# A change to a kernel

A Trainium2 kernel in Tile. Each change is traced through the code before it is run; then its result is given, and at the end why.

## The inputs

From the reference program:

~~~python
D_MODEL = 1024
BATCH = 1
SEQ = 512
DEPTH = 2
GRID_W = 64
CTX_LEN = 256
HEAD_DIM = 64
GROUP_W = D_MODEL // 4
N_HEADS = GROUP_W // HEAD_DIM
N_KV_HEADS = N_HEADS // 2
GQ = N_HEADS // N_KV_HEADS
KV_W = N_KV_HEADS * HEAD_DIM
IN_W = 5 * GROUP_W + 2 * (GROUP_W + 2 * KV_W)
SHORT_CONV = 3
CONF_CONV = 31
WINDOW = 128
Q_BLOCK = 128
N_EXPERTS = 16
EXPERT_FF = D_MODEL
CAPACITY_FACTOR = 2
ROPE_THETA = 10000.0
EPS = 1e-6
DEPTH_2 = 1
ROPE_THETA_2 = 500000.0
D_FF = 2816
MLA_HEADS = 8
MLA_Q_RANK = 256
MLA_KV_RANK = 128
MLA_NOPE = 64
MLA_ROPE = 32
MLA_V = 64
MLA_WIDTH = MLA_HEADS * MLA_V
DIFF_HEADS = 4
DIFF_HEAD_DIM = 64
DIFF_ROT = DIFF_HEAD_DIM // 4
DIFF_WIDTH = DIFF_HEADS * 2 * DIFF_HEAD_DIM
IN_SPLITS = (MLA_Q_RANK, MLA_KV_RANK, MLA_ROPE, DIFF_WIDTH, DIFF_WIDTH, DIFF_WIDTH, D_MODEL, D_MODEL)
IN_COLS = sum(IN_SPLITS)
_first_inputs = second_inputs
_narrow_inputs = second_inputs
_drawn_inputs = setup_inputs
def setup_inputs(seed=0):
    out = dict(first_inputs(seed))
    for name, value in second_inputs(seed + 1).items():
        if name != "x":
            out[name + "_2"] = value
    return out
def setup_inputs(seed=0):
    import zlib
    import numpy as np
    out = dict(_drawn_inputs(seed))
    spreads = {}
    factors = {'sink': 8.0,
     'q_norm_g': 8.0,
     'k_norm_g': 8.0,
     'diff_lam_q2_2': 7.208,
     'diff_lam_k2_2': 7.208}
    for name, (base, spread) in spreads.items():
        noise = np.random.default_rng([zlib.crc32(name.encode()), seed]).standard_normal(out[name].shape)
        drawn = base * np.exp(spread * noise) if base else spread * noise
        out[name] = __import__('jax').numpy.asarray(drawn.astype(out[name].dtype))
    for name, factor in factors.items():
        out[name] = (out[name] * factor).astype(out[name].dtype)
    return out
~~~

## The kernel

This version passes the check below. Parts that the changes do not touch are left out, as marked.

~~~python
from contextlib import ExitStack
import concourse.bass as bass
import concourse.tile as tile
from concourse import mybir
F32 = mybir.dt.float32
F32R = mybir.dt.float32r
BF = mybir.dt.bfloat16
I32 = mybir.dt.int32
U32 = mybir.dt.uint32
AF = mybir.ActivationFunctionType
ALU = mybir.AluOpType
AX = mybir.AxisListType
PSUM = bass.MemoryType.PSUM
DRAM = bass.MemoryType.DRAM
D = 1024
S = 512
C = 256
NX = 4
NC = 2
EPS = 1e-6
NW = 6
NW2 = 7
NEG = -1.0e30
TWO_PI = 6.283185307179586
LAM_INIT = 0.8 - 0.6
PI_PARTS = (6.28125, 0.0019350051879882812, 3.0199159819e-07)
PV = {}
# ... lines 28 to 35 left out
NPV = _n
CT = {}
# ... lines 38 to 44 left out
NCT = _n
RV = {}
# ... lines 47 to 50 left out
NRV = _n
def MARK(_):
    pass
class Kern:
    def __init__(self, tc, ctx, a):
        self.tc, self.nc, self.a = tc, tc.nc, a
        nc = self.nc
        self.const = ctx.enter_context(tc.tile_pool(name="const", bufs=1))
        self.xy = ctx.enter_context(tc.tile_pool(name="xy", bufs=2))
        self.wp = ctx.enter_context(tc.tile_pool(name="wp", bufs=NW))
        self.smp = ctx.enter_context(tc.tile_pool(name="smp", bufs=3))
        self.wx = None
        self.psa = ctx.enter_context(tc.tile_pool(name="psa", bufs=2, space=PSUM))
        self.psd = ctx.enter_context(tc.tile_pool(name="psd", bufs=2, space=PSUM))
        self.psb = ctx.enter_context(tc.tile_pool(name="psb", bufs=2, space=PSUM))
        self.dram = ctx.enter_context(tc.tile_pool(name="dram", bufs=1, space=DRAM))
# ... lines 67 to 72 left out
        self.cap = 2
        self.evn = 0
        self.load_consts()
    def nm(self, s):
        self.n += 1
        return f"{s}{self.n}"
    def phase(self, **pools):
        es = ExitStack()
        for name, bufs in pools.items():
            setattr(self, name, es.enter_context(self.tc.tile_pool(name=self.nm(name), bufs=bufs)))
        return es
    def w8(self, shape, dt=F32, s="w", pool=None):
        return (pool or self.wp).tile([128] + list(shape), dt, name=self.nm(s), tag="w")
    def one(self, pool, shape, dt=F32, s="o", bufs=None):
        return pool.tile([128] + list(shape), dt, name=self.nm(s), tag=s, bufs=bufs)
    def t2(self, shape=(512,), dt=F32, s="t"):
        return self.t2p.tile([128] + list(shape), dt, name=self.nm(s), tag="t2")
    def p3(self, shape=(768,), dt=F32, s="p"):
        return self.p3p.tile([128] + list(shape), dt, name=self.nm(s), tag="p3")
    def sm(self, w, tag, dt=F32, bufs=None):
        return self.smp.tile([128, w], dt, name=self.nm(tag), tag=tag, bufs=bufs)
    def pa(self, shape=(512,)):
        return self.psa.tile([128] + list(shape), F32, name=self.nm("pa"), tag="pa")
    def pd(self, shape=(512,)):
        return self.psd.tile([128] + list(shape), F32, name=self.nm("pd"), tag="pd")
    def pb(self, shape=(1024,)):
        return self.psb.tile([128] + list(shape), F32, name=self.nm("pb"), tag="pb")
    def load_consts(self):
        nc, a, const = self.nc, self.a, self.const
        self.pv = const.tile([128, NPV], F32, name="pv")
        nc.scalar.dma_start(out=self.pv, in_=a["pv"])
        self.ct = const.tile([128, NCT], F32, name="ct")
        nc.scalar.dma_start(out=self.ct, in_=a["cst"])
        self.rv = const.tile([128, NRV], F32, name="rv")
        nc.gpsimd.dma_start(out=self.rv, in_=a["rowv"].to_broadcast([128, NRV]))
        self.ident = self.ctv("ident")
        self.identb = const.tile([128, 128], BF, name="identb")
        nc.vector.tensor_copy(self.identb, self.ident)
        self.mgt = const.tile([128, 128], BF, name="mgtb")
        nc.vector.tensor_copy(self.mgt, self.ctv("mgt"))
        self.mlt = const.tile([128, 128], BF, name="mltb")
        nc.vector.tensor_copy(self.mlt, self.ctv("mlt"))
        self.junk = const.tile([128, 1024], BF, name="junk")
    def pvv(self, name, i0=0, n=None):
        o, w = PV[name]
        n = w - i0 if n is None else n
        return self.pv[:, o + i0:o + i0 + n]
    def ctv(self, name):
        o, w = CT[name]
        return self.ct[:, o:o + w]
    def rvv(self, name, i0=0, n=None):
        o, w = RV[name]
        n = w - i0 if n is None else n
        return self.rv[:, o + i0:o + i0 + n]
    def issue(self):
        shape, ap, kind = self.entries[self.nissued]
        pool = self.wp
        if kind == "x" and self.wx is not None and (self.nissued - self.w0) % (NW + NW2) >= NW:
            pool = self.wx
        t = self.w8(shape, pool=pool)
        self.nc.sync.dma_start(out=t, in_=ap)
        self.ring.append(t)
        self.nissued += 1
    def pump(self):
        while self.nissued < len(self.entries) and self.nissued - self.nfree < self.cap:
            if self.cap > NW and self.entries[self.nissued][2] != "x":
                break
            self.issue()
    def take(self):
        if not self.ring:
            self.issue()
        self.ntaken += 1
        return self.ring.pop(0)
    def rel(self, n):
        self.nfree += n
        self.pump()
    def take_hl(self, pool=None):
        nc = self.nc
        w = self.take()
        shape = list(w.shape[1:])
        hi = self.w8(shape, F32R, "wh", pool)
        lo = self.w8(shape, F32R, "wl", pool)
        n = shape[0] // 2
        for i, s in enumerate((slice(0, n), slice(n, None)) if n else (slice(None),)):
            nc.scalar.copy(hi[:, s], w[:, s])
            (nc.gpsimd if i else nc.vector).tensor_tensor(lo[:, s], w[:, s], hi[:, s].bitcast(F32), op=ALU.subtract)
        self.rel(1)
        return hi, lo
    def rsqrt(self, v, w):
        nc = self.nc
        y = self.sm(w, f"rsy{w}")
        t = self.sm(w, f"rst{w}")
        nc.vector.tensor_scalar(t.bitcast(I32), v.bitcast(I32), 1, None, op0=ALU.logical_shift_right)
        nc.vector.tensor_scalar(y.bitcast(I32), t.bitcast(I32), -1.0, float(0x5F3759DF),
                                op0=ALU.mult, op1=ALU.add)
        for _ in range(3):
            nc.vector.scalar_tensor_tensor(t, y, -0.5, v, op0=ALU.mult, op1=ALU.mult)
            nc.vector.tensor_tensor(t, t, y, op=ALU.mult)
            nc.vector.scalar_tensor_tensor(y, t, 1.5, y, op0=ALU.add, op1=ALU.mult)
        return y
    def rms_scale(self, src, nt):
        nc = self.nc
        ss = self.sm(nt, f"ss{nt}")
        for t in range(nt):
            nc.scalar.activation(out=self.junk, in_=src(t), func=AF.Square, accum_out=ss[:, t:t + 1])
        v = self.sm(nt, f"v{nt}")
        nc.vector.tensor_scalar(v, ss, 1.0 / D, EPS, op0=ALU.mult, op1=ALU.add)
        return self.rsqrt(v, nt)
    def split(self, src, hi, lo, eng=None):
        nc = self.nc
        nc.scalar.copy(hi, src)
        (eng or nc.gpsimd).tensor_tensor(lo, src, hi.bitcast(F32), op=ALU.subtract)
    def evac(self, out, in_):
        self.evn += 1
        if self.evn % 2:
            self.nc.scalar.copy(out, in_)
        else:
            self.nc.vector.tensor_copy(out, in_)
    def mm3(self, ps, l, r, first, last):
        nc = self.nc
        nc.tensor.matmul(ps, lhsT=l[0], rhs=r[0], start=first, stop=False)
        nc.tensor.matmul(ps, lhsT=l[0], rhs=r[1], start=False, stop=False)
        nc.tensor.matmul(ps, lhsT=l[1], rhs=r[0], start=False, stop=last)
    def norm_T(self, xs, nt, acol, bcol, hi, lo):
        nc = self.nc
        n = nt * 128
# ... lines 199 to 208 left out
    def mods_steps(self, rounds):
        nc = self.nc
        for l, r in rounds:
# ... lines 212 to 233 left out
            yield
    def mod(self, l, m, i):
        return self.mods[l][:, m, i * 8:(i + 1) * 8]
    def affine(self, l, m, which):
        a = self.const.tile([128, 8], F32, name=self.nm("aff"))
        self.nc.vector.scalar_tensor_tensor(a, self.mod(l, m, 3 * which + 1), 1.0,
                                            self.pvv("n2" if which else "n1", l * 8, 8),
                                            op0=ALU.add, op1=ALU.mult)
        return a
    def row_bcast(self, vec, out, halves=None):
        nc = self.nc
        for h in range(2):
            ps = self.pa()
            for j in range(4):
                k = 4 * h + j
                nc.tensor.matmul(ps[:, j * 128:(j + 1) * 128], lhsT=vec[:, k:k + 1].to_broadcast([128, 128]),
                                 rhs=self.ident, start=True, stop=True)
            self.evac(out[:, h * 512:(h + 1) * 512], ps)
    def dense_entries(self, name, l, n0, n1, shape):
        for i in range(n0, n1):
            src = self.a[name][l, i] if l is not None else self.a[name][i]
            if len(shape) == 2:
                src = src.rearrange("p (a b) -> p a b", a=shape[0])
            self.entries.append((list(shape), src, "d"))
    def ada_entry(self, l, r, k):
        self.entries.append(([2048], self.a["ada_w"][l * D + k * 128:l * D + (k + 1) * 128, r * 2048:(r + 1) * 2048], "a"))
    def expert_entries(self, l):
        for e in range(16):
            for nm in ("w_gate", "w_up", "w_down"):
                for q in range(4):
                    r0 = (l * 16 + e) * D + q * 256
                    self.entries.append(([2, 1024], self.a[nm][r0:r0 + 256, :].rearrange("(k p) f -> p k f", p=128), "x"))
# ... lines 266 to 283 left out
        def ffn(i):
            for f0, nf in ((0, 6), (6, 5)):
                for p in range(f0, f0 + nf):
                    self.dense_entries(f"f{i}g", None, p, p + 1, (8, 256))
                    self.dense_entries(f"f{i}u", None, p, p + 1, (8, 256))
                for h in range(2):
                    for q in range(3):
                        n = 4 if f0 == 0 or q < 2 else 2
                        r = (2 * f0 + 4 * q) * 128
                        self.entries.append(([n, 512], self.a[f"f{i}d"][r:r + n * 128, h * 512:(h + 1) * 512]
                                             .rearrange("(k p) f -> p k f", p=128), "d"))
# ... lines 295 to 305 left out
    def load_x(self, src, srcc):
        nc = self.nc
        if src is not None:
            self.x = [self.xy.tile([128, 2, 1024], F32, name=self.nm("x"), tag="xy") for _ in range(2)]
            for t in range(4):
                nc.scalar.dma_start(out=self.xt(t), in_=src[t * 128:(t + 1) * 128, :])
        if srcc is not None:
            self.xc = self.xy.tile([128, 2, 1024], F32, name=self.nm("xc"), tag="xyc", bufs=1)
            for t in range(2):
                nc.scalar.dma_start(out=self.ct_(t), in_=srcc[t * 128:(t + 1) * 128, :])
    def xt(self, t):
        return self.x[t // 2][:, t % 2]
    def ct_(self, t):
        return self.xc[:, t]
    def first_block(self):
        nc, a = self.nc, self.a
        self.load_x(a["x"], a["ctx"])
        self.sT = self.const.tile([128, 8, 32], F32, name="sT")
        nc.gpsimd.memset(self.sT, 0.0)
        nc.scalar.activation(out=self.sT[:, :, 0:2], in_=self.pvv("c").rearrange("p (k m) -> p k m", m=2), func=AF.Silu)
        self.mods = [self.const.tile([128, 2, 48], F32, name=f"mods{l}") for l in range(2)]
        self.pump()
        self.rope_angles()
        es = self.phase(t2p=4)
        for _ in self.mods_steps([(0, 0)]):
            pass
        es.close()
        for l in range(2):
            self.layer(l)
    def layer(self, l):
        nc = self.nc
        last = l == 1
        T = [(0, NX, self.xt), (1, NC, self.ct_)]
        es = self.phase(t2p=7, p3p=3, cu=1)
        ea = self.phase(att=1)
        eh = self.phase(hp=1)
        MARK("norm")
        hT = []
        for m, nt, src in T:
            A = self.affine(l, m, 0)
            B = self.mod(l, m, 0)
            r = self.rms_scale(src, nt)
            for t in range(nt):
                nc.vector.tensor_scalar(src(t), src(t), r[:, t:t + 1], None, op0=ALU.mult)
            n = nt * 128
            hi = self.one(self.hp, (8, n), F32R, f"hh{m}")
            lo = self.one(self.hp, (8, n), F32R, f"hl{m}")
            sel = lambda t: (lambda k: t[:, k])
            self.norm_T(src, nt, lambda k: A[:, k:k + 1], lambda k: B[:, k:k + 1], sel(hi), sel(lo))
            hT.append((sel(hi), sel(lo)))
        yT = [self.xy.tile([128, 4, 512], F32, name=self.nm("y"), tag="xy") for _ in range(2)]
        y = [lambda k: yT[k // 4][:, k % 4]]
        if not last:
            ycT = self.xy.tile([128, 8, 256], F32, name=self.nm("yc"), tag="xyc", bufs=1)
            y.append(lambda k: ycT[:, k])
        kq = self.qkv_group(l, hT, last)
        ep = self.phase(ptp=2)
        self.attn_window(l, kq, y[0])
        self.attn_global(l, kq, y[0])
        if not last:
            self.attn_ctx(l, kq, y[1])
        self.conv_group(l, hT, y, last)
        ep.close()
        eh.close()
        ea.close()
        T = T[:1] if last else T
        eo = self.phase(yo=1, wo=4)
        self.out_proj(l, y, T)
        eo.close()
        es.close()
        self.moe(l, T)
    def conv_group(self, l, hT, y, last):
        MARK("conv_group")
        nc = self.nc
        sets = [(0, 512)] if last else [(0, 512), (1, 256)]
        hb = self.sm(62, "hb")
        nc.vector.tensor_scalar(hb, self.pvv("cwb", l * 62, 62), 0.5, None, op0=ALU.mult)
        def two(w, m, n):
            out = []
            for q in range(2):
                pp = self.pd()
                for k in range(8):
                    self.mm3(pp[:, :n], [t[:, k, q * 128:(q + 1) * 128] for t in w],
                             [h(k) for h in hT[m]], k == 0, k == 7)
                out.append(pp)
            return out
        for ch in range(2):
            w = self.take_hl()
            for m, n in sets:
                pv, pg = two(w, m, n)
                th = self.t2((n,))
                nc.scalar.activation(out=th, in_=pg[:, :n], func=AF.Tanh, scale=0.5)
                u = self.t2((n,), s="u")
                nc.vector.scalar_tensor_tensor(u, th, 1.0, pv[:, :n], op0=ALU.add, op1=ALU.mult)
# ... lines 400 to 452 left out
    def qkv_group(self, l, hT, last):
# ... lines 454 to 458 left out
        V = self.one(self.att, (6, 2, 128), s="V")
        W = [self.take_hl() for _ in range(2)]
# ... lines 461 to 467 left out
        for kind in range(2):
            if kind == 1:
                W = [self.take_hl() for _ in range(2)]
# ... lines 471 to 537 left out
    def soft(self, ps, n, scale, sink=None, lam=None, pool=None):
        nc = self.nc
        mx = self.sm(2, "mx")
        for g in range(2):
            nc.vector.reduce_max(out=mx[:, g:g + 1], in_=ps[g][:, :n], axis=AX.X)
        ng = self.sm(2, "ng")
# ... lines 544 to 548 left out
        sm = self.sm(2, "sum")
        P = []
        for g in range(2):
            p = pool.tile([128, 512], F32, name=self.nm("P"), tag="p2") if pool else self.p3((768,), s="P")
# ... lines 553 to 560 left out
        rs = self.sm(2, "rs")
        nc.vector.reciprocal(out=rs, in_=sm)
# ... lines 563 to 574 left out
    def pT(self, P, n):
        nc = self.nc
        kc = n // 128
        PT = self.ptp.tile([128, kc, 256], F32, name=self.nm("PT"), tag="PT")
# ... lines 579 to 587 left out
    def pv_out(self, V, kind, PTs, kts, dst):
        nc = self.nc
        po = self.pa()
        kc = len(kts)
        for c in range(kc):
            for kv in range(2):
                nc.tensor.matmul(po[64 * kv:64 * kv + 64, 0:256], lhsT=V[:, kts[c], kind, kv * 64:(kv + 1) * 64],
                                 rhs=PTs[kv][:, c, :], start=(c == 0), stop=(c == kc - 1))
        for g in range(2):
            self.evac(dst(g), po[:, g * 128:(g + 1) * 128])
    def attn_window(self, l, kq, y):
        MARK("attn_window")
        nc = self.nc
        qT, _, kT, V = kq
        for n in range(4):
            lo, hi = max(0, n - 1), min(3, n + 1)
            nl = hi - lo + 1
            nk = 256 + nl * 128
            PTs = []
            for kv in range(2):
                ps = []
                for g in range(2):
                    p = self.pb()
                    q = qT[64 * g:64 * g + 64, 0, kv, n * 128:(n + 1) * 128]
                    k = kT[0][64 * g:64 * g + 64, kv, :]
                    nc.tensor.matmul(p[:, 0:256], lhsT=q, rhs=k[:, 512:768], start=True, stop=True)
                    for c in range(nl):
                        b = lo + c
                        o = p[:, 256 + c * 128:256 + (c + 1) * 128]
                        msk = None
                        if b == n - 1:
                            msk = self.mlt
                        elif b == n + 1:
                            msk = self.mgt
                        nc.tensor.matmul(o, lhsT=q, rhs=k[:, b * 128:(b + 1) * 128], start=True, stop=msk is None)
                        if msk is not None:
                            nc.tensor.matmul(o, lhsT=self.identb, rhs=msk, start=False, stop=True)
                    ps.append(p)
                P = self.soft(ps, nk, 0.125, self.rvv("sink", l * 4 + 2 * kv, 2))
                PTs.append(self.pT(P, nk))
            self.pv_out(V, 0, PTs, [4, 5] + list(range(lo, hi + 1)),
                        lambda g, n=n: y(4 + g)[:, n * 128:(n + 1) * 128])
    def attn_global(self, l, kq, y):
        MARK("attn_global")
        nc = self.nc
        qT, _, kT, V = kq
        for n in range(4):
            PTs = []
            for kv in range(2):
                ps = []
                for g in range(2):
                    p = self.pb()
                    q = qT[64 * g:64 * g + 64, 1, kv, n * 128:(n + 1) * 128]
                    k = kT[1][64 * g:64 * g + 64, kv, :]
                    nc.tensor.matmul(p[:, 0:512], lhsT=q, rhs=k[:, 0:512], start=True, stop=True)
                    nc.tensor.matmul(p[:, 512:768], lhsT=q, rhs=k[:, 512:768], start=True, stop=True)
                    ps.append(p)
                P = self.soft(ps, 768, 0.125)
                PTs.append(self.pT(P, 768))
            self.pv_out(V, 1, PTs, list(range(6)), lambda g, n=n: y(6 + g)[:, n * 128:(n + 1) * 128])
    def attn_ctx(self, l, kq, y):
        MARK("attn_ctx")
        nc = self.nc
        _, qcT, kT, V = kq
        for kind in range(2):
            for n in range(2):
                PTs = []
                for kv in range(2):
# ... lines 656 to 661 left out
                    P = self.soft(ps, 256, 0.125, self.rvv("sink", l * 4 + 2 * kv, 2) if kind == 0 else None)
                    PTs.append(self.pT(P, 256))
                self.pv_out(V, kind, PTs, [4, 5], lambda g, n=n, kind=kind: y(4 + 2 * kind + g)[:, n * 128:(n + 1) * 128])
    def out_proj(self, l, y, T):
        MARK("out_proj")
        nc = self.nc
        yh = []
        for m, nt, _ in T:
            n = nt * 128
            hi = self.one(self.yo, (8, n), F32R, f"yh{m}")
            lo = self.one(self.yo, (8, n), F32R, f"yl{m}")
            for k in range(8):
                self.split(y[m](k), hi[:, k], lo[:, k])
            yh.append((hi, lo))
        if l == 0:
            self.load_x(self.a["x"], self.a["ctx"])
        else:
            self.load_x(self.xsave, None)
        g1 = []
        for m, nt, _ in T:
            g = self.one(self.yo, (1024,), s=f"g1{m}")
            self.row_bcast(self.mod(l, m, 2), g)
            g1.append(g)
        Ws = [[self.take_hl(self.wo if h else None) for _ in range(2)] for h in range(2)]
        for h in range(2):
            W = Ws[h]
            for m, nt, src in T:
                for t in range(nt):
                    pp = self.pd()
                    for k in range(8):
                        self.mm3(pp, [z[:, k, t * 128:(t + 1) * 128] for z in yh[m]],
                                 [w[:, k % 4] for w in W[k // 4]], k == 0, k == 7)
                    f = self.t2()
                    nc.vector.tensor_tensor(f, pp, g1[m][:, h * 512:(h + 1) * 512], op=ALU.mult)
                    xs = src(t)[:, h * 512:(h + 1) * 512]
                    nc.gpsimd.tensor_tensor(xs, xs, f, op=ALU.add)
    def route(self, l, m, nt, src):
        MARK("route")
        nc = self.nc
        cap = nt * 128 // 8
        dup = 128 // cap
        n = nt * 128
        A = self.affine(l, m, 1)
        B = self.mod(l, m, 3)
        r = self.rms_scale(src, nt)
        xs = self.one(self.rt, (nt, 1024), s="xs")
        xd = self.dram.tile([n, 1024], F32, name=self.nm("xd"))
        for t in range(nt):
            x_ = xs[:, t]
            nc.vector.tensor_scalar(x_, src(t), r[:, t:t + 1], None, op0=ALU.mult)
            nc.scalar.dma_start(out=xd[t * 128:(t + 1) * 128, :], in_=x_)
        hT = self.one(self.rt, (8, n), s="h2T")
        for k in range(8):
            ps = self.pa()
            for t in range(nt):
                nc.tensor.transpose(ps[:, t * 128:(t + 1) * 128], xs[:, t, k * 128:(k + 1) * 128], self.ident)
            if k % 2:
                nc.vector.tensor_scalar(hT[:, k], ps[:, :n], A[:, k:k + 1], B[:, k:k + 1], op0=ALU.mult, op1=ALU.add)
            else:
                nc.scalar.activation(out=hT[:, k], in_=ps[:, :n], func=AF.Identity,
                                     scale=A[:, k:k + 1], bias=B[:, k:k + 1])
        lg = self.pa((nt, 16))
        for t in range(nt):
            for k in range(8):
                nc.tensor.matmul(lg[:, t], lhsT=hT[:, k, t * 128:(t + 1) * 128],
                                 rhs=self.pvv("router", (l * 8 + k) * 16, 16), start=(k == 0), stop=(k == 7))
        aff = self.sm(nt * 16, f"af{nt}").rearrange("p (t e) -> p t e", t=nt)
        mx = self.sm(nt, f"amx{nt}")
        nc.vector.tensor_reduce(out=mx, in_=lg, axis=AX.X, op=ALU.max)
        nc.vector.tensor_tensor(aff, lg, mx[:, :, None].to_broadcast([128, nt, 16]), op=ALU.subtract)
        nc.scalar.activation(out=aff, in_=aff, func=AF.Exp)
        sm = self.sm(nt, f"asm{nt}")
        nc.vector.tensor_reduce(out=sm, in_=aff, axis=AX.X, op=ALU.add)
        rs = self.sm(nt, f"ars{nt}")
        nc.vector.reciprocal(out=rs, in_=sm)
        nc.vector.tensor_tensor(aff, aff, rs[:, :, None].to_broadcast([128, nt, 16]), op=ALU.mult)
        pt = self.pa()
        for t in range(nt):
            nc.tensor.transpose(pt[0:16, t * 128:(t + 1) * 128], aff[:, t], self.ident)
        wk = self.t2((n,), s="wk")
        nc.vector.tensor_copy(wk[0:16], pt[0:16, :n])
        vals = self.sm(128, f"vals{m}", bufs=1)
        idx = self.sm(cap, f"idx{m}", U32, bufs=1)
        for i in range(cap // 8):
            o = vals[0:16, i * 8:(i + 1) * 8]
            nc.vector.max(out=o, in_=wk[0:16])
            nc.vector.max_index(out=idx[0:16, i * 8:(i + 1) * 8], in_max=o, in_values=wk[0:16])
            nc.vector.match_replace(out=wk[0:16], in_to_replace=o, in_values=wk[0:16], imm_value=-1.0)
        ixf = self.sm(128, f"ixf{m}", bufs=1)
        nc.vector.tensor_copy(ixf[0:16].rearrange("p (d c) -> p d c", d=dup),
                              idx[0:16, None, :].to_broadcast([16, dup, cap]))
        nc.vector.tensor_copy(vals[0:16, cap:].rearrange("p (d c) -> p d c", d=dup - 1),
                              vals[0:16, None, 0:cap].to_broadcast([16, dup - 1, cap]))
        pt = self.pa()
        nc.tensor.transpose(pt[:, 0:16], ixf[0:16], self.ident[0:16, 0:16])
        nc.tensor.transpose(pt[:, 16:32], vals[0:16], self.ident[0:16, 0:16])
        ig = self.sm(32, f"ig{m}", bufs=1)
        nc.vector.tensor_copy(ig, pt[:, 0:32])
        gi = self.sm(16, f"gi{m}", I32, bufs=1)
        nc.vector.tensor_scalar(gi, ig[:, 0:16], float(dup), self.ctv("half" if dup == 2 else "quar"),
                                op0=ALU.mult, op1=ALU.add)
        return dict(A=A, B=B, ig=ig, gi=gi, xd=xd, dup=dup, cap=cap, m=m, nt=nt)
    def gather(self, R, e):
        nc = self.nc
        dup, cap = R["dup"], R["cap"]
        w = 1024 // dup
        g = self.t2((w,), s="gat")
        nc.gpsimd.indirect_dma_start(
            out=g, out_offset=None, in_=R["xd"].rearrange("t (h w) -> (t h) w", h=dup),
            in_offset=bass.IndirectOffsetOnAxis(ap=R["gi"][:, e:e + 1], axis=0))
        nj = w // 128
        ps = self.pa()
        for j in range(nj):
            nc.tensor.transpose(ps[:, j * 128:(j + 1) * 128], g[:, j * 128:(j + 1) * 128], self.ident)
        X = self.t2((8, cap), s="X")
        Xv = X.rearrange("p (h j) c -> p h j c", h=dup)
        pv = ps[:, :w].rearrange("p (j h c) -> p h j c", j=nj, h=dup)
        bc = lambda v: v.rearrange("p (h j) -> p h j", h=dup)[:, :, :, None].to_broadcast([128, dup, nj, cap])
        nc.vector.tensor_tensor(Xv, pv, bc(R["A"]), op=ALU.mult)
        nc.vector.tensor_tensor(Xv, Xv, bc(R["B"]), op=ALU.add)
        return X
    def expert_up(self, R, X, Wg, Wu):
        nc = self.nc
        dup, cap = R["dup"], R["cap"]
        w = 1024 // dup
        pp = self.pb((2, 512)) if dup == 2 else self.pd((2, 256))
        for i, W in enumerate((Wg, Wu)):
# ... lines 789 to 796 left out
    def expert_T(self, R, s):
        nc = self.nc
        dup, cap = R["dup"], R["cap"]
        w = 1024 // dup
        nj = w // 128
        pt = self.pa()
        for j in range(nj):
            nc.tensor.transpose(pt[:, j * 128:(j + 1) * 128], s[:, j * 128:(j + 1) * 128], self.ident)
        hT = self.t2((nj, dup, cap), s="hT")
        self.evac(hT.rearrange("p j h c -> p (j h c)"), pt[:, :w])
        return hT
    def expert_down(self, R, e, hT, Wd, Y, g2):
        nc = self.nc
        dup, cap = R["dup"], R["cap"]
        w = 1024 // dup
        nj = w // 128
        py = self.pd()
# ... lines 814 to 817 left out
        per = dup
        o = (e % per) * cap
        for h in range(dup):
            sl = slice(h * cap, (h + 1) * cap)
            nc.vector.scalar_tensor_tensor(Y[o:o + cap, h * w:(h + 1) * w], py[sl, 0:w], R["ig"][sl, 16 + e:17 + e],
                                           g2[sl, h * w:(h + 1) * w], op0=ALU.mult, op1=ALU.mult)
    def combine(self, R, e, Y, src):
        nc = self.nc
        dup, cap, nt = R["dup"], R["cap"], R["nt"]
        n = nt * 128
        yh = self.one(self.yp, (2, 1024), F32R, "Yh")
        self.split(Y, yh[:, 0], yh[:, 1])
        oh = self.t2((n,), F32R, s="oh")
        for d in range(dup):
            sl = slice(d * cap, (d + 1) * cap)
            ee = e - dup + 1 + d
            nc.vector.tensor_scalar(oh[sl], self.iota[sl, :n], R["ig"][sl, ee:ee + 1], None, op0=ALU.is_equal)
        for t in range(nt):
            ps = self.pb()
            for h in range(2):
                for i in range(2):
                    nc.tensor.matmul(ps[:, h * 512:(h + 1) * 512], lhsT=oh[:, t * 128:(t + 1) * 128],
                                     rhs=yh[:, i, h * 512:(h + 1) * 512], start=(i == 0), stop=(i == 1))
            nc.vector.tensor_tensor(src(t), src(t), ps, op=ALU.add)
    def moe(self, l, T):
        MARK("moe")
        nc = self.nc
        ew = self.phase(wx=NW2)
        self.w0 = self.nfree
        es = self.phase(t2p=10)
        er = self.phase(rt=1)
        R, g2 = [], []
        for m, nt, src in T:
            R.append(self.route(l, m, nt, src))
        er.close()
        ey = self.phase(yp=1)
        self.iota = self.one(self.yp, (512,), s="iota")
        nc.gpsimd.iota(self.iota, pattern=[[1, 512]], base=0, channel_multiplier=0, allow_small_or_imprecise_dtypes=True)
        for m, nt, src in T:
            g = self.one(self.yp, (1024,), s=f"g2{m}")
            self.row_bcast(self.mod(l, m, 5), g)
            g2.append(g)
        MARK("experts")
        Y = [None, None]
        self.cap = NW + NW2
        self.pump()
        X = [self.gather(r, 0) for r in R]
        pend = []
        for e in range(16):
            Wg = [self.take() for _ in range(4)]
            Wu = [self.take() for _ in range(4)]
            ss = [self.expert_up(R[0], X[0], Wg, Wu)]
            Xn = [self.gather(R[0], e + 1)] if e < 15 else []
            for f in pend:
                f()
            pend = []
            if len(R) > 1:
                ss.append(self.expert_up(R[1], X[1], Wg, Wu))
                if e < 15:
                    Xn.append(self.gather(R[1], e + 1))
            self.rel(8)
            X = Xn
            Wd = [self.take() for _ in range(4)]
            for r, s_ in zip(R, ss):
                m = r["m"]
                if e % r["dup"] == 0:
                    Y[m] = self.one(self.yp, (1024,), s=f"Y{m}", bufs=2 - m)
                self.expert_down(r, e, self.expert_T(r, s_), Wd, Y[m], g2[m])
                if r is R[-1]:
                    self.rel(4)
                if e % r["dup"] == r["dup"] - 1:
                    pend.append(lambda r=r, e=e, y_=Y[m], src=T[m][2]: self.combine(r, e, y_, src))
        for f in pend:
            f()
        self.wx = None
        self.cap = 2
        self.pump()
        if l == 0:
            self.xsave = self.dram.tile([512, 1024], F32, name="xsave")
            for t in range(4):
                nc.scalar.dma_start(out=self.xsave[t * 128:(t + 1) * 128, :], in_=self.xt(t))
        ey.close()
        es.close()
        ew.close()
    def rope_angles(self):
        MARK("rope_angles")
        nc, const = self.nc, self.const
        es = self.phase(rp=1)
# ... lines 906 to 931 left out
        for name, o, h in (("mla", 0, 16), ("diff", 16, 8)):
            c = const.tile([128, 4, 2, h], F32, name=f"rc{name}")
            z = const.tile([128, 4, 2, h], F32, name=f"rs{name}")
# ... lines 935 to 945 left out
        self.lam = const.tile([128, 1], F32, name="lamb")
        nc.vector.tensor_tensor(self.lam, le[:, 0:1], le[:, 1:2], op=ALU.subtract)
        nc.vector.tensor_scalar(self.lam, self.lam, LAM_INIT, None, op0=ALU.add)
        self.sub8 = const.tile([128, 1], F32, name="sub8")
        nc.vector.tensor_scalar(self.sub8, self.pvv("subln"), 1.0 - LAM_INIT, None, op0=ALU.mult)
        es.close()
    def rotate(self, which, t, src, dst, nh, h):
        nc = self.nc
        c, z = self.rot[which]
        w = 2 * h
        t1 = self.t2((nh, w), s="r1")
        t2 = self.t2((nh, w), s="r2")
        nc.vector.tensor_tensor(t1, src, c[:, t].rearrange("p a i -> p (a i)")[:, None, :].to_broadcast([128, nh, w]), op=ALU.mult)
        for i in range(2):
            nc.vector.tensor_tensor(t2[:, :, i * h:(i + 1) * h], src[:, :, (1 - i) * h:(2 - i) * h],
                                    z[:, t, i, None, :].to_broadcast([128, nh, h]), op=ALU.mult)
        nc.gpsimd.tensor_tensor(dst, t1, t2, op=ALU.add)
    def normed_T(self, gain):
        nc = self.nc
        r = self.rms_scale(self.xt, NX)
        hi = self.one(self.hp, (8, 512), F32R, "hh")
        lo = self.one(self.hp, (8, 512), F32R, "hl")
        es = self.phase(xsp=1)
        xs = self.one(self.xsp, (4, 1024), s="xs")
        for t in range(NX):
            nc.vector.tensor_scalar(xs[:, t], self.xt(t), r[:, t:t + 1], None, op0=ALU.mult)
        self.norm_T(lambda t: xs[:, t], NX, lambda k: self.pvv(gain, k, 1), None, lambda k: hi[:, k], lambda k: lo[:, k])
        es.close()
        return hi, lo
    def row_norm(self, name, out):
        MARK("row_norm")
        nc = self.nc
        r = self.rms_scale(self.xt, NX)
        es = self.phase(rw=1)
        g = self.one(self.rw, (1024,), s="row")
        nc.gpsimd.dma_start(out=g, in_=self.a[name].to_broadcast([128, 1024]))
        for t in range(NX):
            nc.vector.scalar_tensor_tensor(out(t), self.xt(t), r[:, t:t + 1], g, op0=ALU.mult, op1=ALU.mult)
        es.close()
    def ffn(self, gain):
        MARK("ffn")
        nc = self.nc
        es = self.phase(t2p=8, hp=1)
        hT = self.normed_T(gain)
# ... lines 990 to 992 left out
        for nf in (12, 10):
# ... lines 994 to 1005 left out
            for h in range(2):
                acc = [self.pb((2, 512)) for _ in range(2)]
                for q in range(3):
                    n = min(4, nf - 4 * q)
                    W = self.take_hl()
# ... lines 1011 to 1020 left out
    def mix(self):
        MARK("mix")
        nc = self.nc
        es = self.phase(t2p=6, hp=1)
        hT = self.normed_T("mixn")
        save = self.dram.tile([512, 1024], F32, name="xsave2")
# ... lines 1027 to 1030 left out
        qk = [self.xy.tile([128, 4, 512], F32, name=self.nm("dT"), tag="xy") for _ in range(2)]
        Vd = self.xy.tile([128, 4, 512], F32, name="Vd", tag="xyc", bufs=1)
        y8 = lambda pool, dt, s: pool.tile([128, 4, 512], dt, name=self.nm(s), tag="y8")
        def z_group(n, tail):
            W = [self.take_hl() for _ in range(2)]
            for t in range(NX):
                pp = self.pd()
                hh = [h[:, :, t * 128:(t + 1) * 128] for h in hT]
                for k in range(8):
                    self.mm3(pp[:, :n], [h[:, k] for h in hh], [w[:, k % 4] for w in W[k // 4]], k == 0, k == 7)
                tail(t, pp)
# ... lines 1042 to 1044 left out
        V = self.one(self.mp, (4, 512), s="V")
# ... lines 1046 to 1075 left out
        W = self.take_hl()
# ... lines 1077 to 1092 left out
        W = self.take_hl()
# ... lines 1094 to 1106 left out
        ep = self.phase(ptp=2, p2p=3)
        for n in range(4):
            nk = (n + 1) * 128
            for p in range(4):
# ... lines 1111 to 1115 left out
                P = self.soft([s_[:, 0], s_[:, 1]], nk, 96.0 ** -0.5, pool=self.p2p)
                PT = self.pT(P, nk)
# ... lines 1118 to 1124 left out
        def tail_qk(i):
            def f(t, pp):
                o = self.t2(s="dq")
                nc.scalar.copy(o, pp)
                v = lambda a: a.rearrange("p (h d) -> p h d", h=8)[:, :, 0:16]
                self.rotate("diff", t, v(pp), v(o), 8, 8)
                pt = self.pd((4, 128))
                for j in range(4):
                    nc.tensor.transpose(pt[:, j], o[:, j * 128:(j + 1) * 128], self.ident)
                self.evac(qk[i][:, :, t * 128:(t + 1) * 128], pt)
            return f
# ... lines 1136 to 1141 left out
        eo = self.phase(op=4)
        y1 = [y8(self.op, F32R, "y1") for _ in range(2)]
        part = [y8(self.op, F32, "part") for _ in range(2)]
        ep = self.phase(ptp=2, p2p=4, dq=1)
        for n in range(4):
            nk = (n + 1) * 128
            po = self.pa((4, 128))
            for h in range(4):
# ... lines 1150 to 1154 left out
                P = self.soft([s_[:, 0], s_[:, 1]], nk, 0.125, lam=self.lam, pool=self.p2p)[0]
# ... lines 1156 to 1158 left out
                PT = self.ptp.tile([128, 4, 128], F32, name=self.nm("PT"), tag="PT")
# ... lines 1160 to 1198 left out
        def merge(j, th, pp):
            nc.vector.scalar_tensor_tensor(th, th, 1.0, pp, op0=ALU.add, op1=ALU.mult)
            nc.gpsimd.tensor_tensor(th, th, part[j // 4][:, j % 4], op=ALU.add)
            self.split(th, *[m[:, j % 4] for m in mg[j // 4]])
        gated(y1, merge)
        MARK("out2")
        for h in range(2):
            W = [self.take_hl() for _ in range(2)]
# ... lines 1207 to 1216 left out
    def second_block(self):
        self.row_norm("final_g", self.xt)
        self.ffn("f1n")
        self.mix()
        self.ffn("f2n")
        es = self.phase(fin=1)
        o = self.one(self.fin, (4, 1024), s="fo")
        self.row_norm("final_norm", lambda t: o[:, t])
        for t in range(NX):
            self.nc.sync.dma_start(out=self.a["out"][t * 128:(t + 1) * 128, :], in_=o[:, t])
        es.close()
def body(tc, a):
    with ExitStack() as ctx:
        K = Kern(tc, ctx, a)
        K.all_entries()
        K.first_block()
        K.second_block()
def layout(i):
    import numpy as np
    f = np.float32
    def part(v):
        return np.ascontiguousarray(v).reshape(-1, 128).T
# ... lines 1239 to 1247 left out
    rt = i["router_w"].reshape(2, 8, 128, 16).transpose(2, 0, 1, 3).reshape(128, 256)
# ... lines 1249 to 1264 left out
    k = dict(ident=np.eye(128), mgt=np.where(j[None] > j[:, None], NEG, 0.0), mlt=np.where(j[None] < j[:, None], NEG, 0.0),
             cos=tok(np.cos(ang)), sin=tok(np.sin(ang) * sgn),
             half=(j // 64)[:, None], quar=(j // 32)[:, None], invf=np.tile(np.concatenate(iv), (128, 1)))
# ... lines 1268 to 1282 left out
    wo = i["w_out"]
# ... lines 1284 to 1288 left out
    wo = np.stack(rows, 1)
# ... lines 1290 to 1295 left out
    def stat(w, per):
        k = w.shape[0] // 128
        n = w.shape[1] // per
        return np.ascontiguousarray(w.reshape(k, 128, n, per).transpose(2, 1, 0, 3).reshape(n, 128, k * per))
    def mov(w, per, kk=4):
        k = w.shape[0] // 128
        n = w.shape[1] // per
        return np.ascontiguousarray(w.reshape(k // kk, kk, 128, n, per).transpose(3, 0, 2, 1, 4).reshape(n * (k // kk), 128, kk * per))
# ... lines 1304 to 1319 left out
def kernel(**inputs):
    import numpy as np
    import concourse.bacc as bacc
    from concourse.bass_utils import run_bass_kernel_spmd
    arrays = {n: np.ascontiguousarray(v) for n, v in layout({n: np.asarray(v) for n, v in inputs.items()}).items()}
    nc = bacc.Bacc("TRN2", target_bir_lowering=False, num_devices=1)
    a = {n: nc.dram_tensor(n, v.shape, mybir.dt.from_np(v.dtype), kind="ExternalInput").ap() for n, v in arrays.items()}
    a["out"] = nc.dram_tensor("out", (S, D), F32, kind="ExternalOutput").ap()
    with tile.TileContext(nc) as tc:
        body(tc, a)
    r = run_bass_kernel_spmd(nc, [arrays], core_ids=[0])
    return r.results[0]["out"].reshape(1, S, D)
~~~

## The check

Each version is built for the chip and then run in the instruction-level simulator with its race detector on. The run must end, and the outputs must be finite and agree with the reference within bounds. A version can fail by a data race, a semaphore race, a deadlock, NaN or inf, wrong values, a read of memory that it has not written, or a refusal by the build. The simulator fills memory that was never written with NaN and refuses most reads of bytes that still belong to an earlier tile. Tile gives a tile its slot at its first write; tiles of one tag take their slots in the order in which the code first writes them, while other ready work may be reordered; a deadlock over slots is found when the kernel is built.

## Change 1, to the kernel above

~~~diff
--- before.py
+++ after.py
@@ -146,12 +146,12 @@
     def rel(self, n):
         self.nfree += n
         self.pump()
-    def take_hl(self, pool=None):
+    def take_hl(self, pool=None, pool_lo=None):
         nc = self.nc
         w = self.take()
         shape = list(w.shape[1:])
         hi = self.w8(shape, F32R, "wh", pool)
-        lo = self.w8(shape, F32R, "wl", pool)
+        lo = self.w8(shape, F32R, "wl", pool_lo)
         n = shape[0] // 2
         for i, s in enumerate((slice(0, n), slice(n, None)) if n else (slice(None),)):
             nc.scalar.copy(hi[:, s], w[:, s])
@@ -336,7 +336,7 @@
         nc = self.nc
         last = l == 1
         T = [(0, NX, self.xt), (1, NC, self.ct_)]
-        es = self.phase(t2p=7, p3p=3, cu=1)
+        es = self.phase(t2p=7)
         ea = self.phase(att=1)
         eh = self.phase(hp=1)
         MARK("norm")
@@ -359,7 +359,7 @@
             ycT = self.xy.tile([128, 8, 256], F32, name=self.nm("yc"), tag="xyc", bufs=1)
             y.append(lambda k: ycT[:, k])
         kq = self.qkv_group(l, hT, last)
-        ep = self.phase(ptp=2)
+        ep = self.phase(ptp=2, p3p=3, cu=1)
         self.attn_window(l, kq, y[0])
         self.attn_global(l, kq, y[0])
         if not last:
@@ -369,11 +369,11 @@
         eh.close()
         ea.close()
         T = T[:1] if last else T
-        eo = self.phase(yo=1, wo=4)
-        self.out_proj(l, y, T)
+        eo = self.phase(yo=1, wo=3, rt=2)
+        R = self.out_proj(l, y, T)
         eo.close()
         es.close()
-        self.moe(l, T)
+        self.moe(l, T, R)
     def conv_group(self, l, hT, y, last):
         MARK("conv_group")
         nc = self.nc
@@ -665,81 +665,89 @@
     def out_proj(self, l, y, T):
         MARK("out_proj")
         nc = self.nc
-        yh = []
-        for m, nt, _ in T:
-            n = nt * 128
-            hi = self.one(self.yo, (8, n), F32R, f"yh{m}")
-            lo = self.one(self.yo, (8, n), F32R, f"yl{m}")
-            for k in range(8):
-                self.split(y[m](k), hi[:, k], lo[:, k])
-            yh.append((hi, lo))
         if l == 0:
             self.load_x(self.a["x"], self.a["ctx"])
         else:
             self.load_x(self.xsave, None)
-        g1 = []
+        yh, g1 = [], []
         for m, nt, _ in T:
-            g = self.one(self.yo, (1024,), s=f"g1{m}")
+            n = nt * 128
+            g = self.one(self.yo, (1024,), s=f"g1{m}", bufs=1)
             self.row_bcast(self.mod(l, m, 2), g)
             g1.append(g)
-        Ws = [[self.take_hl(self.wo if h else None) for _ in range(2)] for h in range(2)]
-        for h in range(2):
-            W = Ws[h]
-            for m, nt, src in T:
-                for t in range(nt):
+            hi = self.one(self.yo, (8, n), F32R, f"yh{m}", bufs=1)
+            lo = self.one(self.yo, (8, n), F32R, f"yl{m}", bufs=1)
+            for k in range(8):
+                self.split(y[m](k), hi[:, k], lo[:, k], (nc.vector, nc.gpsimd)[k % 2])
+            yh.append((hi, lo))
+            if m == 0:
+                Ws = [[self.take_hl() for _ in range(2)]]
+                self.cap = 1
+                Ws.append([self.take_hl(self.wo, self.wo), self.take_hl(self.wo)])
+                self.cap = 2
+        R = [self.route_init(l, m, nt) for m, nt, _ in T]
+        for m, nt, src in T:
+            for t in range(nt):
+                MARK("out_proj")
+                for h in range(2):
                     pp = self.pd()
                     for k in range(8):
                         self.mm3(pp, [z[:, k, t * 128:(t + 1) * 128] for z in yh[m]],
-                                 [w[:, k % 4] for w in W[k // 4]], k == 0, k == 7)
+                                 [w[:, k % 4] for w in Ws[h][k // 4]], k == 0, k == 7)
                     f = self.t2()
                     nc.vector.tensor_tensor(f, pp, g1[m][:, h * 512:(h + 1) * 512], op=ALU.mult)
                     xs = src(t)[:, h * 512:(h + 1) * 512]
                     nc.gpsimd.tensor_tensor(xs, xs, f, op=ALU.add)
-    def route(self, l, m, nt, src):
-        MARK("route")
-        nc = self.nc
+                MARK("route")
+                self.route_tile(l, R[m], t, src(t))
+            self.route_top(R[m])
+        return R
+    def route_init(self, l, m, nt):
         cap = nt * 128 // 8
-        dup = 128 // cap
         n = nt * 128
-        A = self.affine(l, m, 1)
-        B = self.mod(l, m, 3)
-        r = self.rms_scale(src, nt)
-        xs = self.one(self.rt, (nt, 1024), s="xs")
-        xd = self.dram.tile([n, 1024], F32, name=self.nm("xd"))
-        for t in range(nt):
-            x_ = xs[:, t]
-            nc.vector.tensor_scalar(x_, src(t), r[:, t:t + 1], None, op0=ALU.mult)
-            nc.scalar.dma_start(out=xd[t * 128:(t + 1) * 128, :], in_=x_)
-        hT = self.one(self.rt, (8, n), s="h2T")
+        return dict(A=self.affine(l, m, 1), B=self.mod(l, m, 3), cap=cap, dup=128 // cap, m=m, nt=nt,
+                    xd=self.dram.tile([n, 1024], F32, name=self.nm("xd")),
+                    wk=self.one(self.rt, (n,), s=f"wk{m}", bufs=1))
+    def route_tile(self, l, R, t, x):
+        nc = self.nc
+        m = R["m"]
+        ss = self.sm(1, "ss1")
+        nc.scalar.activation(out=self.junk, in_=x, func=AF.Square, accum_out=ss)
+        v = self.sm(1, "v1")
+        nc.vector.tensor_scalar(v, ss, 1.0 / D, EPS, op0=ALU.mult, op1=ALU.add)
+        r = self.rsqrt(v, 1)
+        xs = self.one(self.rt, (8, 128), s="xs")
+        nc.vector.tensor_scalar(xs.rearrange("p k c -> p (k c)"), x, r, None, op0=ALU.mult)
+        nc.scalar.dma_start(out=R["xd"][t * 128:(t + 1) * 128, :], in_=xs.rearrange("p k c -> p (k c)"))
+        hT = self.one(self.rt, (8, 128), s="h2T")
+        for k4 in range(2):
+            ps = self.pa((4, 128))
+            for j in range(4):
+                nc.tensor.transpose(ps[:, j], xs[:, 4 * k4 + j], self.ident)
+            for j in range(4):
+                k = 4 * k4 + j
+                A, B = R["A"][:, k:k + 1], R["B"][:, k:k + 1]
+                if j % 2:
+                    nc.vector.tensor_scalar(hT[:, k], ps[:, j], A, B, op0=ALU.mult, op1=ALU.add)
+                else:
+                    nc.scalar.activation(out=hT[:, k], in_=ps[:, j], func=AF.Identity, scale=A, bias=B)
+        lg = self.pa((16,))
         for k in range(8):
-            ps = self.pa()
-            for t in range(nt):
-                nc.tensor.transpose(ps[:, t * 128:(t + 1) * 128], xs[:, t, k * 128:(k + 1) * 128], self.ident)
-            if k % 2:
-                nc.vector.tensor_scalar(hT[:, k], ps[:, :n], A[:, k:k + 1], B[:, k:k + 1], op0=ALU.mult, op1=ALU.add)
-            else:
-                nc.scalar.activation(out=hT[:, k], in_=ps[:, :n], func=AF.Identity,
-                                     scale=A[:, k:k + 1], bias=B[:, k:k + 1])
-        lg = self.pa((nt, 16))
-        for t in range(nt):
-            for k in range(8):
-                nc.tensor.matmul(lg[:, t], lhsT=hT[:, k, t * 128:(t + 1) * 128],
-                                 rhs=self.pvv("router", (l * 8 + k) * 16, 16), start=(k == 0), stop=(k == 7))
-        aff = self.sm(nt * 16, f"af{nt}").rearrange("p (t e) -> p t e", t=nt)
-        mx = self.sm(nt, f"amx{nt}")
-        nc.vector.tensor_reduce(out=mx, in_=lg, axis=AX.X, op=ALU.max)
-        nc.vector.tensor_tensor(aff, lg, mx[:, :, None].to_broadcast([128, nt, 16]), op=ALU.subtract)
-        nc.scalar.activation(out=aff, in_=aff, func=AF.Exp)
-        sm = self.sm(nt, f"asm{nt}")
-        nc.vector.tensor_reduce(out=sm, in_=aff, axis=AX.X, op=ALU.add)
-        rs = self.sm(nt, f"ars{nt}")
-        nc.vector.reciprocal(out=rs, in_=sm)
-        nc.vector.tensor_tensor(aff, aff, rs[:, :, None].to_broadcast([128, nt, 16]), op=ALU.mult)
-        pt = self.pa()
-        for t in range(nt):
-            nc.tensor.transpose(pt[0:16, t * 128:(t + 1) * 128], aff[:, t], self.ident)
-        wk = self.t2((n,), s="wk")
-        nc.vector.tensor_copy(wk[0:16], pt[0:16, :n])
+            nc.tensor.matmul(lg, lhsT=hT[:, k], rhs=self.pvv("router", (l * 8 + k) * 16, 16), start=(k == 0), stop=(k == 7))
+        ng = self.sm(1, "amx")
+        nc.vector.tensor_reduce(out=ng, in_=lg, axis=AX.X, op=ALU.max)
+        nc.vector.tensor_scalar(ng, ng, -1.0, None, op0=ALU.mult)
+        aff = self.sm(16, "aff")
+        sm = self.sm(1, "asm")
+        nc.scalar.activation(out=aff, in_=lg, func=AF.Exp, bias=ng, accum_out=sm)
+        nc.vector.reciprocal(out=sm, in_=sm)
+        nc.vector.tensor_scalar(aff, aff, sm, None, op0=ALU.mult)
+        pt = self.pa((128,))
+        nc.tensor.transpose(pt[0:16], aff, self.ident)
+        nc.vector.tensor_copy(R["wk"][0:16, t * 128:(t + 1) * 128], pt[0:16])
+    def route_top(self, R):
+        nc = self.nc
+        m, cap, dup, wk = R["m"], R["cap"], R["dup"], R["wk"]
         vals = self.sm(128, f"vals{m}", bufs=1)
         idx = self.sm(cap, f"idx{m}", U32, bufs=1)
         for i in range(cap // 8):
@@ -760,7 +768,7 @@
         gi = self.sm(16, f"gi{m}", I32, bufs=1)
         nc.vector.tensor_scalar(gi, ig[:, 0:16], float(dup), self.ctv("half" if dup == 2 else "quar"),
                                 op0=ALU.mult, op1=ALU.add)
-        return dict(A=A, B=B, ig=ig, gi=gi, xd=xd, dup=dup, cap=cap, m=m, nt=nt)
+        R.update(ig=ig, gi=gi)
     def gather(self, R, e):
         nc = self.nc
         dup, cap = R["dup"], R["cap"]
@@ -839,17 +847,13 @@
                     nc.tensor.matmul(ps[:, h * 512:(h + 1) * 512], lhsT=oh[:, t * 128:(t + 1) * 128],
                                      rhs=yh[:, i, h * 512:(h + 1) * 512], start=(i == 0), stop=(i == 1))
             nc.vector.tensor_tensor(src(t), src(t), ps, op=ALU.add)
-    def moe(self, l, T):
+    def moe(self, l, T, R):
         MARK("moe")
         nc = self.nc
         ew = self.phase(wx=NW2)
         self.w0 = self.nfree
         es = self.phase(t2p=10)
-        er = self.phase(rt=1)
-        R, g2 = [], []
-        for m, nt, src in T:
-            R.append(self.route(l, m, nt, src))
-        er.close()
+        g2 = []
         ey = self.phase(yp=1)
         self.iota = self.one(self.yp, (512,), s="iota")
         nc.gpsimd.iota(self.iota, pattern=[[1, 512]], base=0, channel_multiplier=0, allow_small_or_imprecise_dtypes=True)
~~~

### Trace

1. The hunks, in order.
- `take_hl` gains `pool_lo`. `lo` goes to `pool_lo or wp`, tag "w".
- `layer`: `p3p=3, cu=1` move from `es` to `ep`, which opens after `qkv_group`. `eo` becomes `yo=1, wo=3, rt=2`. `out_proj` returns `R`, and `moe` receives it.
- `out_proj`: `load_x` moves ahead of the `split` loop. `row_bcast`, the splits and the weight takes interleave per `m`. `cap` is 1 around the second pair of takes. The loop order becomes m, t, h. This touches tags "xy" (bufs 2), "xyc" (bufs 1), "w" in `wp` and `wo`, `yo`, "pd" and "t2".
- `route` splits into `route_init`, `route_tile` and `route_top`. New tiles are `xs` and `h2T` of (8,128) in `rt`, `wk{m}` in `rt`, [128,1] statistics in `smp`, and "pa" tiles.
- `moe` loses the `er` phase and the `route` calls.

2. Other callers of `take_hl`. The only printed call with a pool argument was in `out_proj`. Calls without arguments give `None` for both, so `w8` picks `wp` as before. The printed callers are unchanged.

3. Moved pools. `self.p3` is used in `soft`, which the attention functions reach after `ep` opens. `conv_group` also runs inside `ep`. Whether `qkv_group` uses `p3p` or `cu` lies in lines left out. Release order stays nested: ep, eh, ea, then eo, es.

4. Moved `load_x`. Does creating x before the splits demand a third "xy" slot?
- "xy" has two slots, and at entry to `out_proj` both hold `yT[0]` and `yT[1]`.
- `load_x` creates two new "xy" tiles. Each gets its slot at its first write, `nc.scalar.dma_start(out=self.xt(t), ...)`.
- x[0] (t=0) therefore needs a `yT` tile released. `yT[0]` is released after splits k=0..3 and `yT[1]` after k=4..7.
- For l=0, `xc` (tag "xyc", one slot) needs `ycT` released, which follows the eight splits of m=1.
- The splits read `y[m](k)`. Those lambdas close over `yT` and `ycT`, not `self.x`, so rebinding `self.x` does not redirect them.

5. Do those DMAs block the engine that frees the slots?
- The DMAs are issued on ScalarE, and `split` begins with `nc.scalar.copy(hi, src)` on the same engine, later in the code.
- A strict code-order stream would stall here.
- Tile fixes code order for first writes within one tag, and other ready work may be reordered.
- The copies write `yh0`/`yl0`, tags of `yo` with no earlier tile, so they are ready while the DMA waits for its slot.
- Within "xy" the order is yT[1], yT[0], x[0], x[1], and within "xyc" it is ycT, xc. Neither order is violated.
- The m=0 splits need only `yo` space. The m=1 splits come after the takes in the code but share no tag with them.
- This closes on the stated reordering rule, provided the weight takes hold no cycle, which step 6 counts.

6. Slot count in `wp` (NW = 6). In the new loop order all four weight pairs stay live until the last tile's matmuls, and those matmuls for h=1 need `Ws[1]` written. Call the staged entries wA..wF. At entry `cap=2`, so wA and wB are issued.
- Take 1: hiA and loA are written, making wA, wB, hiA, loA = 4. wA is released after its readers. `rel` issues wC, and the count is 4.
- Take 2: hiB and loB bring it to 6 (wB, wC, hiA, loA, hiB, loB), which fits exactly. wB is released and wD is issued, giving 6.
- `cap=1`. Take 3 pops wC, with hi and lo in `wo` (2 of 3). wC is released, leaving 5. `rel`: nissued is base+4 and nfree base+3, the difference 1 is not below 1, so nothing is issued.
- Take 4 pops wD. hi goes to `wo` (3 of 3). `pool_lo=None` puts loD in `wp`: hiA, loA, hiB, loB, wD, loD = 6. It needs wC's slot, and wC's readers write only `wo`. That fits.
- `rel`: the difference is 0 < 1, so wE is issued. It takes wD's slot once hiD and loD are written, and the count is 6.
- With `cap=2` at take 3, wE would have preceded loD in tag order and made 7. The line `self.cap = 1` closes this.
- The next pump is in `moe`, where `w0 = nfree` is the same value as before. wF, now issued later, waits only for the projection matmuls to release loA. Its pool index is 1 < NW, so it goes to `wp` as before.

7. Projection loop. For each (m,t), two `pd` tiles of 512 fp32 take one bank each, with `start` at k=0 and `stop` at k=7. `Ws[h][k // 4]` and `w[:, k % 4]` match the old indexing. `R[m]` is indexed by m = 0, 1, or only 0 on the last layer. Both halves of `src(t)` are updated before `route_tile` reads it.

8. `route_tile` operands.
- `ss` is written by `accum_out`, then `v`, then `rsqrt(v,1)` with tags rsy1 and rst1.
- `xs` is (8,128), the 1024 columns, and is stored to `xd` rows t*128.. (0..127 first, 384..511 last for m=0).
- `ps` is (4,128) = 2 KiB, one bank, holding four single transposes. ScalarE and VectorE both read it. The Trainium skill, PSUM — Partial Sum Buffer, calls two engines reading one bank × quadrant at once a collision. Both reads are of one tile, and Tile serializes same-bank pairs of two engines within a tensor.
- `hT[:, k]` is [feature, token], and `lg` is [128,16], accumulated over k=0..7 in its own padded bank.
- `ng` = −max, and exp(lg + ng) with the sum goes to `sm`. That equals the old softmax, with sum ≥ 1.
- ScalarE reads PSUM, and GpSimd touches none.
- `pt[0:16]` is [16,128], copied into `wk[0:16, t*128:...]`.
- `route_top` reads only rows 0:16, after all nt column blocks are written.

9. "pa" rotation with two slots. The tiles are ps0, ps1, lg and pt. lg needs ps0 released, whose readers write `hT` in `rt`. pt needs ps1 released, which has happened by then. No cycle forms.

10. What survives `eo.close()`. `gather`, `expert_down` and `combine` use `A` (const), `B` (mods), `xd` (dram), `ig` and `gi` (smp, bufs 1 per m). `wk` is dead after `route_top`. The second layer's `ig0` waits on the first layer's readers, as before.

11. Space. At `out_proj` for l=0, per partition:
- `yo` is 32+16+8 = 56 KiB, unchanged.
- `wo` drops from 32 to 24 KiB.
- `rt` adds xs 2×4, h2T 2×4 and wk 2+1 = 19 KiB.
- `p3p` (9 KiB) and `cu` are gone.
- The net is +2 KiB minus the size of `cu`, which is left out, so the total cannot be formed.
- In the attention phase the open pools are the same set.

12. Weighing. No fault follows on every schedule. The riskiest new access is the ScalarE DMA into x[0], x[1] and `xc` ahead of the splits that free those slots. It closes because the splits write fresh `yo` tags and may be reordered ahead. The `wp` count peaks at exactly 6, held there by `self.cap = 1`. The residual risks rank as a slot deadlock at build, then SBUF space. The forecast is a pass.

Verdict before the run: it passes the check (chance of passing: 64 in 100).

### Result

The version passed the check.

## Why change 1 passed

A near version deadlocked:

~~~text
DeadlockException: Deadlock detected!
Tile wl674_3307 (needed by I-3309, InstTensorTensor from kernel.py::158) is waiting for a slot of tag 'w' of pool 'wo654' (bufs=3); all of that tag's slots are held by wh670_3298, wh673_3306, wl671_3299.
Tile w675_3312 (needed by I-3313, InstDMACopy from kernel.py::133) is waiting for a slot of tag 'w' of pool 'wp' (bufs=6); all of that tag's slots are held by w669_3296, w672_3304, wh664_3282, wh667_3290, wl665_3283, wl668_3291.
Tile pd706_3496 (needed by I-3497, InstMatmult from kernel.py::193) is waiting for a slot of tag 'pd' of pool 'psd' (bufs=2); all of that tag's slots are held by pd689_3381, pd704_3468.
[cut]
~~~

From that version to this one:

~~~diff
--- before.py
+++ after.py
@@ -147,10 +147,10 @@
         self.nfree += n
         self.pump()
-    def take_hl(self, pool=None):
+    def take_hl(self, pool=None, pool_lo=None):
         nc = self.nc
         w = self.take()
         shape = list(w.shape[1:])
         hi = self.w8(shape, F32R, "wh", pool)
-        lo = self.w8(shape, F32R, "wl", pool)
+        lo = self.w8(shape, F32R, "wl", pool_lo)
         n = shape[0] // 2
         for i, s in enumerate((slice(0, n), slice(n, None)) if n else (slice(None),)):
@@ -682,5 +682,8 @@
             yh.append((hi, lo))
             if m == 0:
-                Ws = [[self.take_hl(self.wo if h else None) for _ in range(2)] for h in range(2)]
+                Ws = [[self.take_hl() for _ in range(2)]]
+                self.cap = 1
+                Ws.append([self.take_hl(self.wo, self.wo), self.take_hl(self.wo)])
+                self.cap = 2
         R = [self.route_init(l, m, nt) for m, nt, _ in T]
         for m, nt, src in T:
~~~

With the loop order m, t, h, all four weight pairs (eight tiles of tag "w") stay live until the last token tile, and `wo` has only 3 slots.

The deciding rule comes from the check's description and the message: tiles of one tag take slots in code order, so tiles held together must fit `bufs`.

The original `self.take_hl(self.wo if h else None)` was protected by `wo=4`. The near version kept it at `wo=3`: wh670, wl671 and wh673 fill the pool, and wl674 waits for releases that need its own matmuls. Its source w669, issued by the second take's `rel` and popped by the fourth take, is never freed, so w675 waits in `wp`. The `pd` wait is likely downstream. Tile found this at build, so no program reached a chip.

Here `self.take_hl(self.wo)` leaves `pool_lo=None`, so the fourth `lo` goes to `wp`. That pool then holds four resident tiles, the staged source and this `lo`: 6 of 6.

`self.cap = 1` keeps the next prefetch behind that `lo` in tag order. The message shows `wp` already full with w672 at `cap` 2, so `pool_lo` alone would need 7 (not run). A deadlock over slots is found at build, so the accepted build is what confirms this count.

The trace in hindsight. Step 6 decided it: `wo` at 3 of 3, `wp` at 6 of 6, and 7 without `self.cap = 1`; the holders in the near version's message match that count. Step 12 ranked the early `load_x` DMAs as riskiest, while the near run points at the "w" slots.

The result settles the reordering doubt of step 5, the use of `p3p` and `cu` in `qkv_group` (step 3), and SBUF space (step 11).

Steps 3 and 11 rested on left-out lines, including the 8 KiB `wo` slot. Step 6 assumed two staged entries at entry, and step 10's list of surviving tiles omits the unprinted parts of `expert_up` and `expert_down`.

To carry over. When a change shrinks a pool's `bufs` or reorders loops so that weight tiles live longer, count per pool and tag the tiles held at the peak, in code order, including prefetched tiles issued ahead of a tile that is still needed.
